# A change to a kernel

A Trainium2 kernel in Tile. Each change is traced through the code before it is run; then its result is given, and at the end why.

## The inputs

From the reference program:

~~~python
D_MODEL = 2048
BATCH = 1
SEQ = 256
DEPTH = 1
MIX_W = D_MODEL
DN_HEADS = 8
DN_HEAD_DIM = MIX_W // (2 * DN_HEADS)
DN_W = DN_HEADS * DN_HEAD_DIM
SB_HEADS = 8
SB_HEAD_DIM = MIX_W // (2 * SB_HEADS)
SB_W = SB_HEADS * SB_HEAD_DIM
CONV_K = 4
DN_CHUNK = 64
SB_BLOCK = 128
D_FF = ((8 * D_MODEL // 3 + 255) // 256) * 256
PLE_DIM = 256
RMS_EPS = 1e-6
L2_EPS = 1e-6
IN_SIZES = (DN_W, DN_W, DN_W, DN_W, DN_HEADS, DN_HEADS, SB_W, SB_W, SB_W)
IN_COLS = sum(IN_SIZES)
IN_SPLITS = tuple(int(s) for s in np.cumsum(IN_SIZES)[:-1])
kernel_name = "hybrid_deltanet_stickbreaking_macaron_block"
_drawn_inputs = setup_inputs
def setup_inputs(seed: int = 0) -> dict:
    key = jax.random.key(seed)
    ks = jax.random.split(key, 24)
    f32 = jnp.float32
    nrm = lambda k, shape, fan_in: jax.random.normal(k, shape, f32) * (fan_in ** -0.5)
    gain = lambda k, shape: 1.0 + 0.02 * jax.random.normal(k, shape, f32)
    dt = jnp.exp(jax.random.uniform(ks[20], (DEPTH, DN_HEADS), f32, np.log(1e-3), np.log(1e-1)))
    return {
        "x": jax.random.normal(ks[0], (BATCH, SEQ, D_MODEL), f32),
        "p": jax.random.normal(ks[1], (DEPTH, BATCH, SEQ, PLE_DIM), f32),
        "ffn1_norm": gain(ks[2], (DEPTH, D_MODEL)),
        "ffn1_w_gu": nrm(ks[3], (DEPTH, D_MODEL, 2 * D_FF), D_MODEL),
        "ffn1_w_down": nrm(ks[4], (DEPTH, D_FF, D_MODEL), D_FF),
        "mix_norm": gain(ks[5], (DEPTH, D_MODEL)),
        "w_in": nrm(ks[6], (DEPTH, D_MODEL, IN_COLS), D_MODEL),
        "dn_conv": nrm(ks[7], (DEPTH, CONV_K, 3 * DN_W), CONV_K),
        "dn_a_log": jnp.log(jax.random.uniform(ks[8], (DEPTH, DN_HEADS), f32, 1.0, 16.0)),
        "dn_dt_bias": dt + jnp.log(-jnp.expm1(-dt)),
        "dn_out_norm": gain(ks[9], (DEPTH, DN_HEAD_DIM)),
        "w_out": nrm(ks[10], (DEPTH, MIX_W, D_MODEL), MIX_W),
        "ffn2_norm": gain(ks[11], (DEPTH, D_MODEL)),
        "ffn2_w_gu": nrm(ks[12], (DEPTH, D_MODEL, 2 * D_FF), D_MODEL),
        "ffn2_w_down": nrm(ks[13], (DEPTH, D_FF, D_MODEL), D_FF),
        "ple_norm": gain(ks[14], (DEPTH, D_MODEL)),
        "ple_w_gate": nrm(ks[15], (DEPTH, D_MODEL, D_MODEL), D_MODEL),
        "ple_w_proj": nrm(ks[16], (DEPTH, PLE_DIM, D_MODEL), PLE_DIM),
        "final_norm": gain(ks[17], (D_MODEL,)),
    }
def setup_inputs(seed=0):
    import zlib
    import numpy as np
    out = dict(_drawn_inputs(seed))
    spreads = {}
    factors = {'ffn1_norm': 6.215,
     'mix_norm': 3.966,
     'dn_out_norm': 22.244,
     'ffn2_norm': 22.129,
     'ple_norm': 200.0,
     'final_norm': 22.538,
     'ple_w_gate': 30.872,
     'p': 8.0,
     'ple_w_proj': 8.0}
    for name, (base, spread) in spreads.items():
        noise = np.random.default_rng([zlib.crc32(name.encode()), seed]).standard_normal(out[name].shape)
        drawn = base * np.exp(spread * noise) if base else spread * noise
        out[name] = __import__('jax').numpy.asarray(drawn.astype(out[name].dtype))
    for name, factor in factors.items():
        out[name] = (out[name] * factor).astype(out[name].dtype)
    return out
~~~

## The kernel

This version passes the check below. Parts that the changes do not touch are left out, as marked.

~~~python
from contextlib import ExitStack
import numpy as np
import concourse.bass as bass
import concourse.tile as tile
from concourse import mybir
from concourse._compat import with_exitstack
from concourse.masks import make_identity
F32 = mybir.dt.float32
F32R = mybir.dt.float32r
AF = mybir.ActivationFunctionType
ALU = mybir.AluOpType
AX = mybir.AxisListType
P = 128
T = 256
D = 2048
DFF = 5632
NB = 512
KD = D // P
KF = DFF // P
H = 8
LEAD = 2
PARTS = ((0, 3), (3, 7), (7, 11))
NS = 4
NS_DOWN = tuple(3 if i1 - i0 == 4 else 2 for i0, i1 in PARTS)
W_IN_ORDER = (2, 0, 4, 3, 1, 5, 8, 10, 12, 9, 11, 13, 6, 7)
PLAIN = {"1": 2, "2": 1}
EPS = 1e-6
QSCALE = P ** -0.5
@with_exitstack
def block_kernel(ctx, tc, a, out):
    nc = tc.nc
    PSUM = bass.MemoryType.PSUM
    cp = ctx.enter_context(tc.tile_pool(name="cp", bufs=1))
    wp = ctx.enter_context(tc.tile_pool(name="wp", bufs=1))
    act = ctx.enter_context(tc.tile_pool(name="act", bufs=1))
    sm = ctx.enter_context(tc.tile_pool(name="sm", bufs=1))
    ps = ctx.enter_context(tc.tile_pool(name="ps", bufs=1, space=PSUM))
    def mm_ps(name):
        return ps.tile([P, NB], F32, tag="mm", name=name, bufs=4)
    def mx_ps(name):
        return ps.tile([P, NB], F32, tag="mx", name=name, bufs=4)
    lanes = Lanes(4)
    dr = ctx.enter_context(tc.tile_pool(name="dr", bufs=1, space=bass.MemoryType.DRAM))
    def weight_pair(src, pool=wp, bufs=3, parts=1):
        raw = wp.tile([P, 2, NB], F32, tag="raw", name="raw", bufs=4)
        hi = pool.tile([P, 2, NB], F32R, tag="whi", name="whi", bufs=bufs)
        lo = pool.tile([P, 2, NB], F32R, tag="wlo", name="wlo", bufs=bufs)
        for i in range(parts):
            j = slice(2 * i // parts, 2 * (i + 1) // parts)
            nc.sync.dma_start(out=raw[:, j, :], in_=src[:, j, :])
        for i in range(parts):
            j = slice(2 * i // parts, 2 * (i + 1) // parts)
            nc.scalar.copy(hi[:, j, :], raw[:, j, :])
            nc.vector.tensor_tensor(out=lo[:, j, :], in0=raw[:, j, :], in1=hi[:, j, :], op=ALU.subtract)
        return hi, lo
    order, split, done = [], [], [0, 0]
    def next_weights():
        ahead = max(1, min(LEAD, done[1] // 2))
        while done[0] < len(order):
            kind, src = order[done[0]]
            if kind != "load" and sum(k == kind for k, _ in split) > (ahead if kind == "pair" else 1):
                break
            done[0] += 1
            if kind == "load":
                src()
            elif kind == "sum":
                split.append((kind, next(src.sums)))
            else:
                split.append((kind, weight_pair(src, parts=2 if not done[1] and not split else 1)))
        done[1] += 1
        return split.pop(0)[1]
    def accumulate(outs, xs, nk):
        for g in range(nk // 2):
            whi, wlo = next_weights()
            for j in range(2):
                k = 2 * g + j
                xh, xl = xs(k)
                for t in range(2):
                    c = slice(t * P, (t + 1) * P)
                    st, sp = k == 0, k == nk - 1
                    nc.tensor.matmul(outs[t], xh[:, c], whi[:, j, :], start=st, stop=False)
                    nc.tensor.matmul(outs[t], xh[:, c], wlo[:, j, :], start=False, stop=False)
                    nc.tensor.matmul(outs[t], xl[:, c], whi[:, j, :], start=False, stop=sp)
            lanes.step()
    def products(ps_t, t, xs, ws, n):
        for g, (whi, wlo) in enumerate(ws):
            for j in range(2):
                k = 2 * g + j
                xh, xl = xs(k)
                c = slice(t * P, (t + 1) * P)
                nc.tensor.matmul(ps_t, xh[:, c], whi[:, j, n], start=k == 0, stop=False)
                nc.tensor.matmul(ps_t, xh[:, c], wlo[:, j, n], start=False, stop=False)
                nc.tensor.matmul(ps_t, xl[:, c], whi[:, j, n], start=False, stop=k == 2 * len(ws) - 1)
    zero = act.tile([P, NB], F32, tag="junk", name="zero", bufs=1)
    nc.vector.memset(zero[:, 0:P], 0.0)
    idle = mx_ps("idle")
    for _ in range(10):
        nc.tensor.matmul(idle[:, 0:P], zero[:, 0:P], zero[:, 0:P], start=True, stop=True)
    fill = sm.tile([P, 64], F32, tag="fill", name="fill")
    nc.gpsimd.memset(fill, 0.0)
    gains = cp.tile([P, 4, KD], F32, tag="gains", name="gains")
    nc.scalar.dma_start(out=gains, in_=a["gains"])
    h = act.tile([P, 2, D], F32, tag="h", name="h")
    ident = cp.tile([P, P], F32, tag="ident", name="ident")
    make_identity(nc, ident)
    mhalf = cp.tile([P, 2 * H], F32, tag="mhalf", name="mhalf")
    nc.vector.memset(mhalf, -0.5)
    warm = cp.tile([P, 16], F32, tag="warm", name="warm")
    nc.scalar.copy(warm, mhalf)
    def new_nT():
        hi = [act.tile([P, 4, T], F32R, tag="nTh", name="nTh", bufs=4) for _ in range(4)]
        lo = [act.tile([P, 4, T], F32R, tag="nTl", name="nTl", bufs=4) for _ in range(4)]
        return hi, lo
    def picker(hi, lo):
        return lambda k: (hi[k // 4][:, k % 4, :], lo[k // 4][:, k % 4, :])
    def split_scaled(hi, lo, src, gain):
        nc.scalar.activation(hi, src, AF.Copy, scale=gain)
        nc.vector.scalar_tensor_tensor(out=lo, in0=src, scalar=gain, in1=hi.bitcast(F32),
                                       op0=ALU.mult, op1=ALU.subtract)
    def transposed(src, dst=None):
        scr = dr.tile([P, 2, 4, P], F32, tag="scr", name="scr", bufs=2)
        tmp = [act.tile([P, 4, P], F32, tag="nat", name="tb", bufs=4) for _ in range(2)]
# ... lines 123 to 126 left out
        for t in range(2):
            nc.sync.dma_start(out=scr[:, t], in_=tmp[t])
        yield
        if dst is None:
            dst = [act.tile([P, 4, P], F32, tag="nat", name="tT", bufs=4) for _ in range(2)]
        for c in range(4):
            part = slice(32 * c, 32 * c + 32)
            if isinstance(dst, list):
                for t in range(2):
                    nc.sync.dma_start(out=dst[t][part], in_=scr[:, t, c, :].rearrange("(q x) i -> x q i", q=4))
            else:
                nc.sync.dma_start(out=dst[part], in_=scr[:, :, c, :].rearrange("(q x) t i -> x t q i", q=4))
        yield
        yield
        return dst
    def norm_block_behind(nT, which, j, tmp):
        hi, lo = nT
        yield
        tT = tmp()
        yield from transposed(lambda t: h[:, t, block(j)], tT)
        for kk in range(4):
            split_scaled(*(n[j][:, kk, :].rearrange("p (t q y) -> p (t q) y", t=2, q=4) for n in (hi, lo)),
                         tT[:, :, :, 32 * kk:32 * kk + 32].rearrange("p t q y -> p (t q) y"),
                         gains[:, which, 4 * j + kk:4 * j + kk + 1])
            if kk == 1:
                yield
    def norm_block(nT, which, j, tmp, lane=0):
        if j < 3:
            lanes.add(lane, norm_block_behind(nT, which, j, tmp))
            return
        hi, lo = nT
        for kk in range(2):
            tr = mx_ps("tr_n")
            for q in range(2):
                k = 4 * j + 2 * kk + q
                for t in range(2):
                    nc.tensor.transpose(tr[:, q * T + t * P:q * T + (t + 1) * P],
                                        h[:, t, k * P:(k + 1) * P], ident)
            for q in range(2):
                k = 4 * j + 2 * kk + q
                split_scaled(hi[j][:, 2 * kk + q, :], lo[j][:, 2 * kk + q, :],
                             tr[:, q * T:(q + 1) * T], gains[:, which, k:k + 1])
    def sumsq(stat, t, c, col):
        n = c.stop - c.start
        junk = act.tile([P, NB], F32, tag="junk", name="junk", bufs=1)
        nc.scalar.activation(junk[:, 0:n], h[:, t, c], AF.Square, accum_out=stat[:, t, col:col + 1])
    def block(j):
        return slice(j * NB, (j + 1) * NB)
    def new_stat():
        st = sm.tile([P, 2, 5], F32, tag="stat", name="stat", bufs=2)
        nc.vector.memset(st, 0.0)
        return st
    def rstd(stat, t=None):
        st, n = (stat, 2) if t is None else (stat[:, t:t + 1, :], 1)
        r = sm.tile([P, n], F32, tag="rstd", name="rstd", bufs=2)
        nc.vector.tensor_reduce(out=r, in_=st, axis=AX.X, op=ALU.add)
        nc.vector.tensor_scalar(out=r, in0=r, scalar1=1.0 / D, scalar2=EPS, op0=ALU.mult, op1=ALU.add)
        r2 = sm.tile([P, n], F32, tag="rstd2", name="rstd2", bufs=2)
        nc.gpsimd.tensor_tensor(out=r2, in0=r, in1=mhalf[:, 0:n], op=ALU.pow)
        return r2
    current, sides = [None], {}
    class Group:
        def __init__(self, kind, part, src, quarters, ns, bank, nb=0):
            self.kind, self.part, self.src, self.ns, self.nb, self.bank = kind, part, src, ns, nb, bank
            self.quarters, self.raw = quarters, {}
            self.last = part == len(PARTS) - 1
            self.banks = self.follower = None
            self.plain = [(b, g) for b in range(2) for g in range(ns, len(src[0]))]
            if kind == "dn" and nb == 0:
                self.plain.sort(key=lambda x: x[1] >= len(src[0]) - 2)
            self.sums = self.all_sums()
        def new_banks(self):
            new = mx_ps if self.bank else mm_ps
            self.banks = [new(x) for x in (("d0", "d1") * 2 if self.kind == "dn" else ("g0", "g1", "u0", "u1"))]
        def load(self, j, b):
            self.raw[j, b] = raw = current[0].tile([P, NS, NB], F32, tag=self.home[j, b], name="R")[:, 0:self.ns]
            self.queue.dma_start(out=raw, in_=self.quarters[b][j])
        def loads(self, last=None):
            free = [last.home[q] for q in ((0, 1), (1, 0), (0, 0), (1, 1))] if last else ["R0", "R1", "R2", "R3"]
            self.queue = nc.gpsimd if last else nc.sync
            use = (0, 0), (0, 1), (1, 1), (1, 0)
            self.home = dict(zip(use, free))
            return [("load", lambda q=q: self.load(*q)) for q in use]
        def all_sums(self):
            fp = current[0]
            def halved(j, b):
                w = self.raw[j, b]
                hi = fp.tile([P, NS, NB], F32R, tag="shi", name="shi", bufs=2)[:, 0:self.ns]
                lo = fp.tile([P, NS, NB], F32R, tag="slo", name="slo", bufs=2)[:, 0:self.ns]
                nc.scalar.copy(hi, w)
                nc.vector.tensor_tensor(out=lo, in0=w, in1=hi, op=ALU.subtract)
                return hi, lo
            def add(x, y):
                nc.vector.tensor_tensor(out=self.raw[x], in0=self.raw[x], in1=self.raw[y], op=ALU.add)
            def add_loaded(x, y):
                nc.gpsimd.dma_start(out=self.raw[x], in_=self.quarters[y[1]][y[0]], accum_op=ALU.add)
            for i, q in enumerate(((0, 0), (0, 0), (0, 0), (0, 1), (1, 0), (0, 0), (1, 1))):
                ws = halved(*q)
# ... lines 225 to 232 left out
        def product(self, i):
# ... lines 234 to 244 left out
            def add(out, x, op):
                part = act.tile([P, NB], F32, tag="nat", name="part", bufs=4)
                nc.scalar.copy(part, x)
                nc.vector.tensor_tensor(out=out, in0=out, in1=part, op=op)
# ... lines 249 to 254 left out
    def plan(n):
        def sources(name, blk):
            q, pairs = a[name + "q"][blk], a[name][blk]
            return [q[:, :, g, :].rearrange("j p n -> p j n") for g in range(q.shape[2])] + \
                [pairs[g] for g in range(pairs.shape[0])], q
        groups = []
        for p, (i0, i1) in enumerate(PARTS):
            for i in range(i0, i1):
                plain = PLAIN[n]
                if i < plain:
                    src = [([a[f"w_gu{n}0"][2 * i + b][g] for g in range(KD // 2)], None) for b in range(2)]
                else:
                    src = [sources("w_gu" + n, 2 * (i - plain) + b) for b in range(2)]
                groups.append(Group("gu", p, [x[0] for x in src], [x[1] for x in src], NS if i >= plain else 0,
                                    len(groups) % 2))
            for nb in (0, 2):
                src = [sources(f"w_down{n}{p}", nb + b) for b in range(2)]
                groups.append(Group("dn", p, [x[0] for x in src], [x[1] for x in src], NS_DOWN[p], len(groups) % 2, nb))
        if n == "1":
            groups[0].plain.sort(key=lambda x: x[1])
        made, carried = [], []
        for i, group in enumerate(groups):
            group.follower = follower = groups[i + 1] if i + 1 < len(groups) else None
            after = groups[i + 2] if i + 2 < len(groups) else None
            n_plain = len(group.plain)
            at, loads, carried = [], {0: carried}, []
            if follower is not None and follower.ns:
                first = 8 if not group.ns else 1 if group.kind == follower.kind else 2
                at = [min(first + j, n_plain - 1) for j in range(7)]
                if not group.ns:
                    loads.setdefault(max(at[0] - 5, 0), []).extend(follower.loads())
                if after is not None and after.ns:
                    *three, last = after.loads(follower)
                    for x, one in zip((4, 5, 6), three):
                        loads.setdefault(at[x], []).append(one)
                    carried = [last]
            todo = []
            for j, (b, g) in enumerate(group.plain):
# ... lines 293 to 302 left out
    order += [("pair", a["w_in"][blk][g]) for blk in W_IN_ORDER for g in range(KD // 2)]
    order += [("pair", a["w_out"][nb][g]) for nb in range(4) for g in range(KD // 2)]
    ffn_plan["2"] = plan("2")
    for nb in range(3):
        order += [("pair", a["w_pg"][nb][g]) for g in range(KD // 2)] + [("pair", a["w_pp"][nb])]
    order.append(("pair", a["w_pp"][3]))
    def halves(kind, his, los, ns, wait=0):
        for _ in range(wait):
            yield
        fp = current[0]
        sh = fp.tile([P, NS, 2, 2, P], F32R, tag="Sh", name="Sh")
        sl = fp.tile([P, NS, 2, 2, P], F32R, tag="Sl", name="Sl")
        def side(i, g):
            if i in (0, 4, 5):
                k, t = 2 * (g % 2) + (i > 0), i // 5
                c = slice(t * P, (t + 1) * P)
                return his[g // 2][:, k, c], los[g // 2][:, k, c]
            j, t = {1: (1, 1), 2: (0, 0), 3: (0, 1), 6: (1, 0)}[i]
            return sh[:, g, j, t, :], sl[:, g, j, t, :]
        sides[kind] = side
        for g0 in range(0, ns, 2):
            n = min(2, ns - g0)
            hi, lo = his[g0 // 2], los[g0 // 2]
            x = fp.tile([P, 2 * NB], F32, tag="sil", name="S")[:, 0:n * NB]
            nc.vector.tensor_tensor(out=x, in0=hi[:, 0:2 * n].bitcast(F32).rearrange("p k x -> p (k x)"),
                                    in1=lo[:, 0:2 * n].bitcast(F32).rearrange("p k x -> p (k x)"), op=ALU.add)
            xv = x.rearrange("p (g j t y) -> p g j t y", g=n, j=2, t=2)
            a11, a12, a21, a22 = (xv[:, :, j, t, :] for t in range(2) for j in range(2))
            for o, y, z, op in ((a22, a21, a22, ALU.subtract), (a21, a21, a11, ALU.subtract),
                                (a11, a22, a11, ALU.subtract), (a12, a11, a12, ALU.add)):
                nc.vector.tensor_tensor(out=o, in0=y, in1=z, op=op)
            sx = [y[:, g0:g0 + n].rearrange("p g j t y -> p (g j t y)") for y in (sh, sl)]
            nc.scalar.copy(sx[0], x)
            nc.vector.tensor_tensor(out=sx[1], in0=x, in1=sx[0], op=ALU.subtract)
            yield
    def ffn(n, nT, r, scale, next_norm, stat):
        xs = picker(*nT)
        late = callable(r)
        with tc.tile_pool(name="ffn", bufs=1) as fp:
            hTh, hTl = [], []
            def down_input(u, sil, th, tl, landing, back):
                for t in range(2):
                    nc.vector.scalar_tensor_tensor(out=sil[:, t, :], in0=u[t], scalar=r[:, t:t + 1], in1=sil[:, t, :],
                                                   op0=ALU.mult, op1=ALU.mult)
                yield
                tb = fp.tile([P, 4, 2, P], F32, tag="tT", name="tb")
                for t in range(2):
                    nc.vector.transpose(tb[:, :, t].rearrange("p c (j x) -> p c j x", j=4),
                                        sil[:, t, :].rearrange("p (j c x) -> p c j x", j=4, c=4))
                yield
                scr = dr.tile([P, 4, 2, P], F32, tag="scr2", name="scr2", bufs=2)
                nc.sync.dma_start(out=scr, in_=tb)
                for _ in range(landing):
                    yield
                tT = fp.tile([P, 4, 2, P], F32, tag="tT", name="tT")
                for c in range(4):
                    nc.sync.dma_start(out=tT[32 * c:32 * c + 32].rearrange("x q t i -> x q (t i)"),
                                      in_=scr[:, c].rearrange("(q x) t i -> x q (t i)", q=4))
                for _ in range(back):
                    yield
                for t in range(2):
                    hi, lo = (x[:, :, t * P:(t + 1) * P].rearrange("p j (q y) -> p q j y", q=4) for x in (th, tl))
                    tv = tT[:, :, t].rearrange("p q (j y) -> p q j y", j=4)
                    nc.scalar.copy(hi, tv)
                    nc.vector.tensor_tensor(out=lo, in0=tv, in1=hi, op=ALU.subtract)
            def gated(g):
                sil = fp.tile([P, 2, NB], F32, tag="sil", name="sil")
                for t in range(2):
                    nc.scalar.activation(sil[:, t, :], g[t], AF.Silu, scale=r[:, t:t + 1])
                return sil
            nxt = None
            current[0] = fp
            lanes.add(1, halves("gu", *nT, NS, 6 if late else 0))
            for group, todo in ffn_plan[n]:
                dn = group.kind == "dn"
                i0 = PARTS[group.part][0]
                if dn and group.nb and not group.last:
                    lanes.add(1, halves("gu", *nT, NS))
                elif not dn and group.follower.kind == "dn":
                    lanes.add(1, halves("dn", hTh[i0:], hTl[i0:], NS_DOWN[group.part]))
                if dn and group.last and nxt is None:
                    nxt = new_nT()
                if group.banks is None:
                    group.new_banks()
                for kind, one in todo:
# ... lines 388 to 391 left out
                    whi, wlo = next_weights()
                    for j in range(2):
                        k = 2 * g + j
                        xh, xl = picker(hTh, hTl)(2 * PARTS[group.part][0] * 2 + k) if dn else xs(k)
                        st, sp = not group.ns and k == 0, k == 2 * len(group.src[b]) - 1
                        for t in range(2):
                            c = slice(t * P, (t + 1) * P)
                            out = group.banks[2 * b + t]
                            nc.tensor.matmul(out, xh[:, c], whi[:, j, :], start=st, stop=False, skip_group_check=True)
                            nc.tensor.matmul(out, xh[:, c], wlo[:, j, :], start=False, stop=False, skip_group_check=True)
                            nc.tensor.matmul(out, xl[:, c], whi[:, j, :], start=False, stop=sp, skip_group_check=True)
                    lanes.step()
                    if g < len(group.src[b]) - 1:
                        continue
                    outs = group.banks[2 * b:2 * b + 2]
                    if dn:
                        nb = group.nb + b
                        for t in range(2):
                            hb = h[:, t, block(nb)]
                            nc.vector.scalar_tensor_tensor(out=hb, in0=outs[t], scalar=scale, in1=hb,
                                                           op0=ALU.mult, op1=ALU.add)
                            if group.last:
                                sumsq(stat, t, block(nb), nb)
                        if group.last:
                            norm_block(nxt, next_norm, nb, lambda x=("tT", "sil")[nb % 2]:
                                       fp.tile([P, 2, 4, P], F32, tag=x, name="tT"), nb % 2)
                            lanes.advance(nb % 2)
                    elif b == 0:
                        if not late:
                            sil = gated(outs)
                    else:
                        if late:
                            r = r()
                            sil = gated(group.banks[0:2])
                            late = False
                        th = fp.tile([P, 4, T], F32R, tag="hTh", name="hTh", bufs=max(i1 - i0 for i0, i1 in PARTS))
                        tl = fp.tile([P, 4, T], F32R, tag="hTl", name="hTl", bufs=max(i1 - i0 for i0, i1 in PARTS))
                        hTh.append(th)
                        hTl.append(tl)
                        i0, i1 = PARTS[group.part]
                        last = len(hTh) == i1
                        gen = down_input(outs, sil, th, tl, 2, (3 if i1 - i0 == 4 else 2) if last else 4)
                        next(gen)
                        lanes.add(0, gen)
                        if last:
                            lanes.advance(0)
                            lanes.advance(0)
        return nxt
    nT = new_nT()
    def load_x(k0):
        xp = act.tile([P, 2, T], F32, tag="nat", name="xT", bufs=4)
        if k0 == 0:
            nc.sync.dma_start(out=xp[:, 0, :], in_=a["xT"][:, 0, :])
            nc.scalar.dma_start(out=xp[:, 1, :], in_=a["xT"][:, 1, :])
        else:
            nc.sync.dma_start(out=xp, in_=a["xT"][:, k0:k0 + 2, :])
        for k in (k0, k0 + 1):
            split_scaled(nT[0][k // 4][:, k % 4, :], nT[1][k // 4][:, k % 4, :], xp[:, k - k0, :],
                         gains[:, 0, k:k + 1])
    stat = new_stat()
    r_first = []
    def first_loads():
        todo = [(t, j) for t in range(2) for j in range(4)]
        xs_at = {2 * k - 1 if k < 4 else k + 3: 2 * k for k in range(1, KD // 2)}
        for i in range(1, 16):
            if i in xs_at:
                load_x(xs_at[i])
            if 5 <= i < 13:
                t, j = todo[i - 5]
                nc.sync.dma_start(out=h[:, t, block(j)], in_=a["x"][t * P:(t + 1) * P, block(j)])
            if 7 <= i < 15:
                t, j = todo[i - 7]
# ... lines 464 to 466 left out
    load_x(0)
    lanes.add(0, first_loads())
    def r1():
        lanes.drain()
        return r_first[0]
    stat2 = new_stat()
# ... lines 473 to 475 left out
    stat = new_stat()
    nT = mixer(tc, nc, a, act, mm_ps, mx_ps, accumulate, picker, new_nT, norm_block, sumsq, block, lanes, transposed,
               nT, r, h, stat, ident, mhalf)
    r = rstd(stat)
# ... lines 480 to 482 left out
    with tc.tile_pool(name="fin", bufs=1) as fp:
        fg = fp.tile([P, D], F32, tag="fg", name="fg")
        nc.scalar.dma_start(out=fg, in_=a["final_norm"].broadcast_to([P, D]))
        ph = fp.tile([P, 2, T], F32R, tag="ph", name="ph")
        pl = fp.tile([P, 2, T], F32R, tag="pl", name="pl")
        def split_p():
            pT = act.tile([P, 2, T], F32, tag="nat", name="pT", bufs=4)
            nc.sync.dma_start(out=pT, in_=a["pT"])
            for _ in range(3):
                yield
            nc.scalar.copy(ph, pT)
            nc.vector.tensor_tensor(out=pl, in0=pT, in1=ph, op=ALU.subtract)
        lanes.add(2, split_p())
        stat = new_stat()
        hf = fp.tile([P, 2, D], F32, tag="hf", name="hf")
        xs = picker(*nT)
        def gated(e, gt, c, t, col):
            n = c.stop - c.start
            s = act.tile([P, NB], F32, tag="nat", name="sg", bufs=4)[:, 0:n]
            nc.scalar.activation(s, gt, AF.Sigmoid, scale=r[:, t:t + 1])
            nc.vector.tensor_tensor(out=s, in0=e, in1=s, op=ALU.mult)
            nc.vector.tensor_tensor(out=h[:, t, c], in0=h[:, t, c], in1=s, op=ALU.add)
            sumsq(stat, t, c, col)
            nc.vector.tensor_tensor(out=hf[:, t, c], in0=h[:, t, c], in1=fg[:, c], op=ALU.mult)
        def embed(nb):
            e = [mx_ps("e") for _ in range(2)]
            accumulate(e, lambda k: (ph[:, k, :], pl[:, k, :]), 2)
            return e
        for nb in range(3):
            gt = [mm_ps("gt") for _ in range(2)]
            accumulate(gt, xs, KD)
            e = embed(nb)
            for t in range(2):
                gated(e[t], gt[t], block(nb), t, nb)
        e = embed(3)
        ws = [weight_pair(a["w_pg"][3][g], fp, KD // 2) for g in range(KD // 2)]
        for t in range(2):
            n = NB >> t
            for i in range(NB // n):
                gt = mm_ps("gt")[:, 0:n]
                products(gt, t, xs, ws, slice(i * n, (i + 1) * n))
                gated(e[t][:, i * n:(i + 1) * n], gt, slice(3 * NB + i * n, 3 * NB + (i + 1) * n), t, 3 + i)
            rt = rstd(stat, t)
            for j in range(4):
                c = slice(j * NB, (j + 1) * NB)
                if j % 2:
                    nc.scalar.activation(hf[:, t, c], hf[:, t, c], AF.Copy, scale=rt)
                else:
                    nc.vector.tensor_scalar(out=hf[:, t, c], in0=hf[:, t, c], scalar1=rt, scalar2=None, op0=ALU.mult)
                nc.sync.dma_start(out=out[t * P:(t + 1) * P, c], in_=hf[:, t, c])
class Lanes:
    def __init__(self, n):
        self.q = [[] for _ in range(n)]
    def add(self, lane, gen):
        self.q[lane].append(gen)
    def advance(self, lane):
        if self.q[lane]:
            try:
                next(self.q[lane][0])
            except StopIteration:
                self.q[lane].pop(0)
    def step(self):
        for lane in range(len(self.q)):
            self.advance(lane)
    def drain(self):
        while any(self.q):
            self.step()
def mixer(tc, nc, a, act, mm_ps, mx_ps, accumulate, picker, new_nT, norm_block, sumsq, block, lanes, transposed,
          nT, r, h, stat, ident, mhalf):
    xs = picker(*nT)
    C64 = P // 2
    CONV, CHAIN, STICK, SYSTEM = 0, 1, 2, 3
    blocks = list(W_IN_ORDER)
    with tc.tile_pool(name="mix", bufs=1) as mp, \
            tc.tile_pool(name="dram", bufs=1, space=bass.MemoryType.DRAM) as dp:
        one = mp.tile([P, 1], F32, tag="one", name="one")
        nc.gpsimd.memset(one, 1.0)
        tri = mp.tile([P, P], F32, tag="tri", name="tri")
        nc.gpsimd.memset(tri, 1.0)
        nc.gpsimd.affine_select(out=tri, in_=tri, pattern=[[1, P]], compare_op=ALU.is_ge, fill=0.0,
                                base=0, channel_multiplier=-1)
        nc.gpsimd.memset(tri[0:C64, C64:P], 0.0)
        conv = mp.tile([P, 3 * H, 4], F32, tag="conv", name="conv")
        nc.scalar.dma_start(out=conv, in_=a["conv"])
        onorm = mp.tile([P, P], F32, tag="onorm", name="onorm")
        nc.scalar.dma_start(out=onorm, in_=a["dn_out_norm"].broadcast_to([P, P]))
        alog = mp.tile([P, H], F32, tag="alog", name="alog")
        nc.scalar.dma_start(out=alog, in_=a["a_log"].broadcast_to([P, H]))
        dtb = mp.tile([P, H], F32, tag="dtb", name="dtb")
        nc.scalar.dma_start(out=dtb, in_=a["dt_bias"].broadcast_to([P, H]))
        Z = mp.tile([P, H, P], F32, tag="Z", name="Z")
        nc.gpsimd.memset(Z, 0.0)
        X = mp.tile([P, H, C64], F32, tag="X", name="X")
        nc.gpsimd.memset(X, 0.0)
        def natural(blk):
            assert blk == blocks.pop(0)
            o = [mm_ps("pj") for _ in range(2)]
            accumulate(o, xs, KD)
            return o
        def to_sbuf(o, dst=None):
            res = []
            for t in range(2):
                s = dst[t] if dst else act.tile([P, NB], F32, tag="nat", name="nat", bufs=4)
                nc.scalar.activation(s, o[t], AF.Copy, scale=r[:, t:t + 1])
                res.append(s)
            return res
        def transpose_pair(nat, pr):
            tr = mx_ps("tr_p")
            for q in range(2):
                for t in range(2):
                    nc.tensor.transpose(tr[:, q * T + t * P:q * T + (t + 1) * P],
                                        nat[t][:, (2 * pr + q) * P:(2 * pr + q + 1) * P], ident)
            return tr
        def transpose4(name, src):
            tr = mx_ps(name)
            for c in range(4):
                nc.tensor.transpose(tr[:, c * P:(c + 1) * P], src(c), ident)
            return tr
        def bc(x):
            return x.rearrange("p (c o) -> p c o", o=1).broadcast_to([P, 4, P])
        def v3(x):
            return x.rearrange("p (c e) -> p c e", c=4)
        def s2(name):
            return mp.tile([P, NB], F32, tag="s2", name=name, bufs=4)
        def w4(name, dt=F32):
            return mp.tile([P, 4 * T], dt, tag="w4", name=name, bufs=6)
        def small(name):
            return mp.tile([P, 2, H], F32, tag=name, name=name)
        xa, beta, nbeta, g, tmp = small("xa"), small("beta"), small("nbeta"), small("g"), small("tmp")
        sB, eG, eT = small("sB"), small("eG"), small("eT")
        cs = mp.tile([P, 3, 2, H], F32, tag="cs", name="cs")
        gc, g1, g2 = cs[:, 0], cs[:, 1], cs[:, 2]
        decayed = []
        def decay_and_beta():
            wab = mp.tile([P, KD, 16], F32, tag="sol", name="wabr")
# ... lines 618 to 620 left out
            wpad = mp.tile([P, 4, P], F32R, tag="s2", name="wpad", bufs=4)
# ... lines 622 to 642 left out
            ab = mp.tile([P, 2, 16], F32, tag="ab", name="ab")
# ... lines 644 to 653 left out
            ea = mp.tile([P, H], F32, tag="ea", name="ea")
# ... lines 655 to 680 left out
        fill = mp.tile([P, 88], F32, tag="fill", name="fill")
        nc.gpsimd.memset(fill, 0.0)
        knq = [[mp.tile([P, 4, 2, P], F32, tag="kq", name="knq", bufs=4) for _ in range(2)] for _ in range(2)]
        kdec = [mp.tile([P, NB], F32, tag="kd", name="kdec", bufs=2) for _ in range(2)]
        vn_ = [w4("v").rearrange("p (t x) -> p t x", t=2) for _ in range(2)]
        rq = [mp.tile([P, 8], F32, tag="rq", name="rq", bufs=2) for _ in range(2)]
        ready = [0, 0]
        def rnorm(tr, ss, t):
            for c in range(4):
                junk = act.tile([P, NB], F32, tag="junk", name="junk", bufs=1)
                nc.scalar.activation(junk[:, 0:P], tr[:, c * P:(c + 1) * P], AF.Square,
                                     accum_out=ss[:, t * 4 + c:t * 4 + c + 1])
        def inv_sqrt(ss, dst):
            nc.vector.tensor_scalar(out=dst, in0=ss, scalar1=EPS, scalar2=None, op0=ALU.add)
            nc.gpsimd.tensor_tensor(out=dst, in0=dst, in1=mhalf[:, 0:8], op=ALU.pow)
        def conv_silu(nat, part, hg):
            y = mp.tile([P, 4 * T + P], F32, tag="cT", name="cT", bufs=4)[:, 0:4 * T]
# ... lines 698 to 709 left out
            if part == 0:
                yv = y.rearrange("p (c t x) -> p c t x", c=4, t=2)
                for t in range(2):
                    nc.scalar.activation(knq[hg][t][:, :, 1, :], yv[:, :, t, :], AF.Silu)
                src = lambda c, t: knq[hg][t][:, c, 1, :]
            else:
                nc.scalar.activation(y, y, AF.Silu)
                src = lambda c, t: y[:, c * T + t * P:c * T + (t + 1) * P]
            yield
            if (part, hg) == (1, 0):
                yield
            trs = [transpose4("tr_b", lambda c: src(c, t)) for t in range(2)]
            if part == 2:
                for t in range(2):
                    nc.scalar.copy(vn_[hg][:, t], trs[t])
            else:
                ss = mp.tile([P, 8], F32, tag="ss", name="ss", bufs=2)
                for t in range(2):
                    rnorm(trs[t], ss, t)
                if part == 0:
                    inv_sqrt(ss, rq[hg])
                else:
                    inv_sqrt(ss, ss)
                    yield
# ... lines 734 to 740 left out
                    for t in range(2):
                        tr = transpose4("tr_kn", lambda c: kns[t][:, c * P:(c + 1) * P])
                        nc.scalar.copy(knq[hg][t][:, :, 0, :], v3(tr))
            ready[hg] += 1
            yield
        def dn_block(part, hg):
            nat = to_sbuf(natural(2 * part + hg))
            lanes.add(CONV, conv_silu(nat, part, hg))
        o_nat = [mp.tile([P, 2, NB], F32, tag="onat", name="onat", bufs=2) for _ in range(2)]
        systems, solved, chain_done = {}, [False, False], [False, False]
        def system(hg):
            hs = slice(hg * 4, hg * 4 + 4)
            kq = knq[hg]
            while not decayed:
                yield
            dec = w4("dec").rearrange("p (t c i) -> p t c i", t=2, c=4)
            for t in range(2):
                gb = transpose4("gb", lambda c: gc[:, t, hg * 4 + c:hg * 4 + c + 1].broadcast_to([P, P]))
                for b, s in ((0, gc), (C64, sB)):
                    nc.vector.tensor_tensor(out=dec[:, t, :, b:b + C64], in0=v3(gb)[:, :, b:b + C64],
                                            in1=bc(s[:, t, hs])[:, :, 0:C64], op=ALU.subtract)
                nc.gpsimd.affine_select(out=dec[:, t], in_=dec[:, t], pattern=[[0, 4], [1, P]],
                                        compare_op=ALU.is_ge, fill=-1e30, base=0, channel_multiplier=-1)
                nc.scalar.activation(dec[:, t], dec[:, t], AF.Exp)
            yield
            yield
            while ready[hg] < 3:
                yield
            nc.vector.tensor_tensor(out=v3(kdec[hg]), in0=v3(kdec[hg]), in1=bc(eT[:, 0, hs]), op=ALU.mult)
            AT = w4("AT").rearrange("p (t c i) -> p t c i", t=2, c=4)
# ... lines 771 to 784 left out
            N = dec.rearrange("p t c i -> p (t c) i")
            sc = dp.tile([H, 4, 32, 32], F32, tag="sc", name="sc", bufs=2)
            for b in range(4):
                nc.sync.dma_start(out=sc[:, b].rearrange("x j i -> j x i"),
                                  in_=N[32 * b:32 * b + 32, :, 32 * b:32 * b + 32])
            while hg and not solved[0]:
                yield
            L = mp.tile([P, 4 * T], F32, tag="lt", name="L")
            nc.sync.dma_start(out=L, in_=sc.rearrange("x b j i -> (x b) (j i)")
                              .rearrange("q (o n) -> q o n", o=1).broadcast_to([32, 4, 1024]))
            sol = mp.tile([P, 8, 32], F32, tag="sol", name="sol")
            nc.sync.dma_start(out=sol, in_=a["eye32"].rearrange("(o g) n -> o g n", o=1).broadcast_to([32, 4, 256]))
            for _ in range(5):
                yield
            systems[hg] = AT, N, L, sol
        def chain(hg):
            hs = slice(hg * 4, hg * 4 + 4)
            kq, v, o = knq[hg], vn_[hg], o_nat[hg]
            while hg not in systems:
                yield
            AT, N, L, sol = systems[hg]
            nc.vector.memset(L[:, 0:1024:33], 1.0)
            Lv = L.rearrange("p (j i) -> p i j", j=32)
            for i in range(1, 32):
                pm = mp.tile([P, 8, 32], F32, tag="pm", name="pm")
# ... lines 810 to 814 left out
            sc2 = dp.tile([H, 4, 32, 32], F32, tag="sc2", name="sc2", bufs=2)
            nc.sync.dma_start(out=sc2.rearrange("x b (g c) i -> (x b g) (c i)", g=4),
                              in_=sol.rearrange("p c i -> p (c i)"))
            solved[hg] = True
            for b in range(4):
                nc.sync.dma_start(out=Z[32 * b:32 * b + 32, :, 32 * b:32 * b + 32],
                                  in_=sc2[:, b].rearrange("x m i -> m x i"))
            for _ in range(5):
# ... lines 823 to 856 left out
            def each(pst, lhs, rhs):
                for c in range(4):
                    cc = slice(c * P, (c + 1) * P)
                    nc.tensor.matmul(pst[:, cc], lhs(c), rhs[:, cc], start=True, stop=True)
            up = mx_ps("up")
            each(up, lambda c: Z[:, c, :], v[:, 0])
            u = s2("u")
            nc.vector.tensor_tensor(out=v3(u), in0=v3(up), in1=bc(beta[:, 0, hs]), op=ALU.mult)
            yield
            sp_ = mx_ps("sp")
            each(sp_, lambda c: kdec[hg][:, c * P:(c + 1) * P], u)
            S = s2("S")
            nc.scalar.copy(S, sp_)
            op0 = mx_ps("op0")
            each(op0, lambda c: AT[:, 0, c, :], u)
            nc.scalar.copy(o[:, 0], op0)
            yield
            ks = mx_ps("ks")
            each(ks, lambda c: kq[1][:, c, 0, :], S)
            R = s2("R")
            nc.vector.tensor_tensor(out=v3(R), in0=v3(ks), in1=bc(eG[:, 1, hs]), op=ALU.mult)
            nc.vector.tensor_tensor(out=R, in0=v[:, 1], in1=R, op=ALU.subtract)
            qs = mx_ps("qs")
            each(qs, lambda c: kq[1][:, c, 1, :], S)
            nc.vector.tensor_tensor(out=v3(o[:, 1]), in0=v3(qs), in1=bc(eG[:, 1, hs]), op=ALU.mult)
            yield
            vp = mx_ps("vp")
            each(vp, lambda c: Z[:, 4 + c, :], R)
            vn = s2("vn")
            nc.vector.tensor_tensor(out=v3(vn), in0=v3(vp), in1=bc(beta[:, 1, hs]), op=ALU.mult)
            yield
            op1 = mx_ps("op1")
            each(op1, lambda c: AT[:, 1, c, :], vn)
            nc.vector.tensor_tensor(out=o[:, 1], in0=op1, in1=o[:, 1], op=ALU.add)
            coef = mp.tile([P, 8], F32, tag="coef", name="coef", bufs=2)
# ... lines 892 to 895 left out
            nc.vector.tensor_scalar(out=coef, in0=coef, scalar1=QSCALE * QSCALE / P, scalar2=EPS,
                                    op0=ALU.mult, op1=ALU.add)
            nc.gpsimd.tensor_tensor(out=coef, in0=coef, in1=mhalf[:, 0:8], op=ALU.pow)
            yield
            yield
# ... lines 901 to 910 left out
        def sb_transposed(nat, dst, part, hg):
            if part == 0:
                parts = yield from transposed(lambda t: nat[t])
                qv = dst.rearrange("p (c t q y) -> p t q c y", c=4, t=2, q=4)
                for t in range(2):
                    nc.scalar.copy(qv[:, t], parts[t].rearrange("p q (c y) -> p q c y", c=4))
            else:
                yield from transposed(lambda t: nat[t], dst.rearrange("p (t q x) -> p t q x", t=2, q=4))
            sb_ready[hg] += 1
        def sb_block(part, hg):
            full = mp.tile([P, 4 * T], F32, tag="sb", name="sb", bufs=6)
            o = natural(8 + 2 * part + hg)
            (sq, sk, sv)[part].append(full)
            if part < 2:
                lanes.add(CONV, sb_transposed(to_sbuf(o), full, part, hg))
            else:
                to_sbuf(o, [full[:, t * NB:(t + 1) * NB] for t in range(2)])
                sb_ready[hg] += 1
        sbT = ([], [])
        def stick_a(hd):
# ... lines 931 to 936 left out
            st = mp.tile([P, 3, P + T], F32, tag="cT", name="st", bufs=4)
# ... lines 938 to 940 left out
            for x, fill in ((sg, 0.0), (om, 1.0)):
                xd = x.rearrange("p (b s) -> p b s", b=3)[:, 0:3:2, :]
                nc.gpsimd.affine_select(out=xd, in_=xd, pattern=[[0, 2], [-1, P]], compare_op=ALU.is_ge, fill=fill,
                                        base=-1, channel_multiplier=1)
            for b, w in ((0, P), (P, T)):
# ... lines 946 to 951 left out
        def stick_b(st):
            at = mx_ps("at")
            for b in range(3):
                nc.tensor.transpose(at[:, b * P:(b + 1) * P], st[:, 0, b * P:(b + 1) * P], ident)
            nc.scalar.copy(st[:, 1], at[:, 0:P + T])
        def stick_c(hd, st):
            hg, c = hd // 4, hd % 4
            aT = st[:, 1]
            o = mx_ps("so")
            nc.tensor.matmul(o[:, 0:T], sv[hg][:, c * P:(c + 1) * P], aT[:, 0:T], start=True, stop=False)
            nc.tensor.matmul(o[:, P:T], sv[hg][:, NB + c * P:NB + (c + 1) * P], aT[:, T:T + P], start=False, stop=True)
            hi, lo = sbT[0][hg][:, c, :], sbT[1][hg][:, c, :]
            nc.scalar.copy(hi, o[:, 0:T])
            nc.vector.tensor_tensor(out=lo, in0=o[:, 0:T], in1=hi, op=ALU.subtract)
        def stick():
            while not chain_done[0] or 1 not in systems:
                yield
            for part in range(2):
                sbT[part].append(mp.tile([P, 4, T], F32R, tag="kq", name="sbT", bufs=4))
# ... lines 971 to 984 left out
        def gate(y, hg):
# ... lines 986 to 989 left out
            yT = mp.tile([P, 4 * T + P], F32, tag="cT", name="yT", bufs=4)[:, 0:4 * T] \
                .rearrange("p (t q x) -> p t q x", t=2, q=4)
            yield from transposed(lambda t: y[t], yT)
            if hg == 0:
                th, tl = (mp.tile([P, 4 * T], F32R, tag="sb", name="dnT", bufs=6)
                          .rearrange("p (c x) -> p c x", c=4) for _ in range(2))
            else:
                th, tl = (mp.tile([P, 4, T], F32R, tag="kq", name="dnT", bufs=4) for _ in range(2))
# ... lines 998 to 1014 left out
        for hg in range(2):
            zp = natural(6 + hg)
            y = [act.tile([P, NB], F32, tag="nat", name="zg", bufs=4) for _ in range(2)]
# ... lines 1018 to 1020 left out
        nxt = new_nT()
        def pick(k):
            oT, hg = ((dnT, 0), (sbT, 0), (sbT, 1), (dnT, 1))[k // 4]
            while len(oT[0]) <= hg or oT is sbT and lanes.q[STICK]:
                lanes.step()
            return oT[0][hg][:, k % 4, :], oT[1][hg][:, k % 4, :]
        for nb in range(4):
# ... lines 1028 to 1033 left out
            norm_block(nxt, 2, nb, lambda: mp.tile([P, 4 * T + P], F32, tag="cT", name="tT", bufs=4)[:, 0:4 * T]
                       .rearrange("p (t q x) -> p t q x", t=2, q=4))
    return nxt
def _blocks(w, cols=NB):
    k, n = w.shape
    return np.ascontiguousarray(w.reshape(k // 256, 2, P, n // cols, cols).transpose(3, 0, 2, 1, 4))
def _parted(m, name, b, ns):
    m[name + "q"] = np.ascontiguousarray(b[:, :ns].transpose(0, 3, 2, 1, 4))
    m[name] = np.ascontiguousarray(b[:, ns:])
# ... lines 1043 to 1052 left out
        nb = DFF // NB
# ... lines 1054 to 1057 left out
        for p, (i0, i1) in enumerate(PARTS):
# ... lines 1059 to 1074 left out
def kernel(**inputs):
# ... lines 1076 to 1079 left out
    for name, v in _layout(inputs).items():
        arrays[f"in_{name}"] = v
        aps[name] = nc.dram_tensor(f"in_{name}", v.shape, mybir.dt.from_np(v.dtype), kind="ExternalInput").ap()
    out = nc.dram_tensor("out_dram", (T, D), F32, kind="ExternalOutput").ap()
# ... lines 1084 to 1088 left out
~~~

## The check

Each version is built for the chip and then run in the instruction-level simulator with its race detector on. The run must end, and the outputs must be finite and agree with the reference within bounds. A version can fail by a data race, a semaphore race, a deadlock, NaN or inf, wrong values, a read of memory that it has not written, or a refusal by the build. The simulator fills memory that was never written with NaN and refuses most reads of bytes that still belong to an earlier tile. Tile gives a tile its slot at its first write; tiles of one tag take their slots in the order in which the code first writes them, while other ready work may be reordered; a deadlock over slots is found when the kernel is built.

## Change 1, to the kernel above

~~~diff
--- before.py
+++ after.py
@@ -340,7 +340,7 @@
         late = callable(r)
         with tc.tile_pool(name="ffn", bufs=1) as fp:
             hTh, hTl = [], []
-            def down_input(u, sil, th, tl, landing, back):
+            def down_input(u, sil, th, tl, steps):
                 for t in range(2):
                     nc.vector.scalar_tensor_tensor(out=sil[:, t, :], in0=u[t], scalar=r[:, t:t + 1], in1=sil[:, t, :],
                                                    op0=ALU.mult, op1=ALU.mult)
@@ -349,16 +349,13 @@
                 for t in range(2):
                     nc.vector.transpose(tb[:, :, t].rearrange("p c (j x) -> p c j x", j=4),
                                         sil[:, t, :].rearrange("p (j c x) -> p c j x", j=4, c=4))
-                yield
                 scr = dr.tile([P, 4, 2, P], F32, tag="scr2", name="scr2", bufs=2)
-                nc.sync.dma_start(out=scr, in_=tb)
-                for _ in range(landing):
-                    yield
+                nc.gpsimd.dma_start(out=scr, in_=tb)
                 tT = fp.tile([P, 4, 2, P], F32, tag="tT", name="tT")
                 for c in range(4):
-                    nc.sync.dma_start(out=tT[32 * c:32 * c + 32].rearrange("x q t i -> x q (t i)"),
-                                      in_=scr[:, c].rearrange("(q x) t i -> x q (t i)", q=4))
-                for _ in range(back):
+                    nc.gpsimd.dma_start(out=tT[32 * c:32 * c + 32].rearrange("x q t i -> x q (t i)"),
+                                        in_=scr[:, c].rearrange("(q x) t i -> x q (t i)", q=4))
+                for _ in range(steps):
                     yield
                 for t in range(2):
                     hi, lo = (x[:, :, t * P:(t + 1) * P].rearrange("p j (q y) -> p q j y", q=4) for x in (th, tl))
@@ -413,9 +410,8 @@
                             if group.last:
                                 sumsq(stat, t, block(nb), nb)
                         if group.last:
-                            norm_block(nxt, next_norm, nb, lambda x=("tT", "sil")[nb % 2]:
-                                       fp.tile([P, 2, 4, P], F32, tag=x, name="tT"), nb % 2)
-                            lanes.advance(nb % 2)
+                            norm_block(nxt, next_norm, nb, lambda: fp.tile([P, 2, 4, P], F32, tag="tT", name="tT"))
+                            lanes.advance(0)
                     elif b == 0:
                         if not late:
                             sil = gated(outs)
@@ -430,11 +426,11 @@
                         hTl.append(tl)
                         i0, i1 = PARTS[group.part]
                         last = len(hTh) == i1
-                        gen = down_input(outs, sil, th, tl, 2, (3 if i1 - i0 == 4 else 2) if last else 4)
+                        gen = down_input(outs, sil, th, tl, (4 if i1 - i0 == 4 else 3) if last else 10)
                         next(gen)
+                        lanes.finish(0)
                         lanes.add(0, gen)
                         if last:
-                            lanes.advance(0)
                             lanes.advance(0)
         return nxt
     nT = new_nT()
@@ -543,6 +539,9 @@
                 self.q[lane].pop(0)
     def step(self):
         for lane in range(len(self.q)):
+            self.advance(lane)
+    def finish(self, lane):
+        while self.q[lane]:
             self.advance(lane)
     def drain(self):
         while any(self.q):
~~~

### Trace

1. Hunks in order.
 - `down_input` takes `steps` in place of `landing, back`.
 - The yield between the vector transposes and the `scr` DMA goes, as do the `landing` yields. The DMAs move from `nc.sync` to `nc.gpsimd`. Buffers: `tb` and `tT` (tag "tT", one slot of 4 x 2 x 128 x 4 = 4096 bytes per partition) and `scr2` (DRAM, `bufs=2`).
 - `norm_block` in the last down groups always uses tag "tT" and lane 0; tag "sil" and lane 1 drop out. `lanes.advance(0)` replaces `lanes.advance(nb % 2)`.
 - The call passes 3 or 4 steps for the last tile of a part and 10 otherwise; `lanes.finish(0)` is new; one `advance(0)` goes.
 - `Lanes.finish` is new.

2. Are the moved DMAs legal? `tb`, `scr` and `tT` are all F32, so there is no cast, and they lie in SBUF or DRAM, not PSUM. The Trainium skill's page on DMA lets GpSimd issue plain copies. Each `tT` DMA writes 32 partitions x 4 runs of 256 floats, about 128 descriptors, which is small. Legal.

3. Does `tT` read `scr` before it has landed? The same skill page says that two DMAs on one queue are not ordered and that the completion semaphore must be waited on. The removed yields were only tracing distance; they emitted no wait. `scr` is a pool tile written by `dma_start(out=scr, in_=tb)` and read by the four that follow, so a RAW edge with a semaphore is generated. `tT` shares one slot with `tb`, so its first write waits until the DMA that reads `tb` has finished. Slot order is tb, tT, tb, tT, as the code writes them. Closed by the tracked accesses.

4. Advances per ordinary tile. `next(gen)` runs the multiply. Advance 1 runs the transposes and all DMAs and stops at the first of 10 yields; advance 10 is at the tenth; advance 11 writes `th` and `tl`. The old split came at advance 8. A gate/up group with `ns` = 4 has 2 x (8 - 4) = 8 plain items, hence 8 printed steps; the split is then not yet emitted at group end, and `lanes.finish(0)` emits it there.

5. Does `halves("dn", hTh[i0:], ...)` read an unwritten `th`? It is added at the start of the last gate/up group of a part.
 - Part 0, `ns` 2: it reads `his[0]` = th0. For n = "2", group 0 is plain (16 items) and group 1 has 8; th0's generator is finished at the end of group 1 by `finish`. Written.
 - Part 1, `ns` 3: it reads th3 and th4. th4's generator starts at the end of gu4 and is finished at the end of gu5; `halves` starts in gu6. Written.
 - Part 2 has the same counts as part 1. No unwritten read.

6. The last tile of a part. `finish` empties lane 0, so the generator is at the head. One `advance(0)` emits transposes and DMAs (yield 1).
 - Four-tile part, `steps` = 4: steps 1 to 3 reach yield 4, and step 4 splits. The down plain list for nb = 0 sorts to g = 3,4,5 for both b (6 items), then 6,7. The last th is k 12 to 15, that is g 6 and 7, first read at item 6. Step 4 precedes it.
 - Three-tile part, `steps` = 3: split at step 3; four items (g 2,3 twice) come before g 4,5. In order.
 The earlier ths of the part are split by `finish` at the latest, before item 0.

7. Tag "sil": `gated`'s tile is last read by the transposes, now and before in advance 1. `step` visits lane 0 before lane 1, so the "S" tile of `halves` in lane 1 comes after that read. For the last tile, the explicit `advance(0)` emits the transposes. Order of first writes holds.

8. Can `finish(0)` spin for ever? It advances lane 0 alone. Lane 0 in `ffn` holds `down_input`, `norm_block_behind` and, in the first pass, `first_loads`, which `r1` has drained by then. None printed polls another lane's state. `th` tiles have four slots; th4's split is emitted after the part 0 down groups that read th0, so no slot cycle appears.

9. Norm blocks in one lane. Printed yields per generator: one at the start, then in `transposed` one after the scr DMAs and two after the dst DMAs, and one at kk == 1: six advances, more if the left-out lines of `transposed` yield. First last-part down group (10 items): N0 is added after item 7 and gets a1; items 8, 9 give a2, a3; N1 is added and the extra advance gives N0 a4. Second group: items 0, 1 give a5, a6 and end N0; items 2 to 4 give N1 a1 to a3; N2 is added and the extra advance gives N1 a4; items 5, 6 end N1; items 7 to 9 give N2 a1 to a3; the extra advance gives a4. Tag "tT" is used strictly one generator after another, so the single slot does not cross.

10. What is left: N2's a5 and a6, the `split_scaled` reads of `tT`, fall after `with tc.tile_pool(name="ffn")` has closed, unless an unseen line steps more. With the old two lanes, N2 took a2 to a6 at items 5 to 9. Do those late splits come before the readers of `nTh[2]`? If nothing drains between, the mixer's `accumulate` steps after each pair: step 1 gives a5 (k = 8, 9), step 2 gives a6 (k = 10, 11), and k = 8 is first read at pair 4. One more hidden yield per generator would leave a3 to a7, landing at step 4 for k = 8, 9 and step 5 for k = 10, 11, still just ahead of pairs 4 and 5. So values are in order.

11. Do the late reads of `tT` meet another tile's bytes? The mixer opens a pool whose tiles may take those bytes. A tile's release depends on all of its accessors and is generated after tracing, so a new tile in those bytes waits for the splits; the splits depend only on `tT`, gains and free nTh and nTl slots, not on the mixer, so no cycle is visible. Lines 473 to 475 may drain as well; they are left out. This rests on release by accessor.

12. GpSimd's neighbours: quarter loads, `accum_op` DMAs and pow share its queue. The added DMAs wait on vector transposes emitted earlier, and each load follows the sums that free its R slot. A starved SWDGE only delays them.

13. Weighing: tile order, slots and DRAM ordering close by tracked accesses. The riskiest new access is N2's read of `tT` past the pool's end, closed by the release that waits on every accessor. The forecast is a pass, with a leftover risk there.

Verdict before the run: it passes the check (chance of passing: 64 in 100).

### Result

The version passed the check.

## Why change 1 passed

A near version deadlocked:

~~~text
DeadlockException: Deadlock detected!
Tile S_10494 (needed by I-10495, InstTensorTensor from kernel.py::327) is waiting for a slot of tag 'sil' of pool 'ffn' (bufs=1); all of that tag's slots are held by sil_10297.
Tile R_10637 (needed by I-10638, InstDMACopy from kernel.py::203) is waiting for a slot of tag 'R2' of pool 'ffn' (bufs=1); all of that tag's slots are held by R_10364.
Tile R_10697 (needed by I-10698, InstDMACopy from kernel.py::203) is waiting for a slot of tag 'R3' of pool 'ffn' (bufs=1); all of that tag's slots are held by R_10322.
[cut]
~~~

From that version to this one:

~~~diff
--- before.py
+++ after.py
@@ -341,10 +341,9 @@
         with tc.tile_pool(name="ffn", bufs=1) as fp:
             hTh, hTl = [], []
-            def down_input(u, sil, th, tl, before, behind):
+            def down_input(u, sil, th, tl, steps):
                 for t in range(2):
                     nc.vector.scalar_tensor_tensor(out=sil[:, t, :], in0=u[t], scalar=r[:, t:t + 1], in1=sil[:, t, :],
                                                    op0=ALU.mult, op1=ALU.mult)
-                for _ in range(before):
-                    yield
+                yield
                 tb = fp.tile([P, 4, 2, P], F32, tag="tT", name="tb")
                 for t in range(2):
@@ -357,5 +356,5 @@
                     nc.gpsimd.dma_start(out=tT[32 * c:32 * c + 32].rearrange("x q t i -> x q (t i)"),
                                         in_=scr[:, c].rearrange("(q x) t i -> x q (t i)", q=4))
-                for _ in range(behind):
+                for _ in range(steps):
                     yield
                 for t in range(2):
@@ -428,9 +427,10 @@
                         i0, i1 = PARTS[group.part]
                         last = len(hTh) == i1
-                        gen = down_input(outs, sil, th, tl, *((0, 4 if i1 - i0 == 4 else 3) if last else (2, 7)))
+                        gen = down_input(outs, sil, th, tl, (4 if i1 - i0 == 4 else 3) if last else 10)
+                        next(gen)
+                        lanes.finish(0)
+                        lanes.add(0, gen)
                         if last:
-                            lanes.finish(0, 2)
-                        next(gen)
-                        lanes.add(2 * (len(hTh) % 2), gen)
+                            lanes.advance(0)
         return nxt
     nT = new_nT()
@@ -541,8 +541,7 @@
         for lane in range(len(self.q)):
             self.advance(lane)
-    def finish(self, *lanes):
-        for lane in lanes:
-            while self.q[lane]:
-                self.advance(lane)
+    def finish(self, lane):
+        while self.q[lane]:
+            self.advance(lane)
     def drain(self):
         while any(self.q):
~~~

The most fragile place is the single slot of tag "sil". `gated` fills it, `down_input` reads it last in the vector transposes, and `halves` writes its "S" tile under the same tag. The transposes must run before that write.

In the passing version, `next(gen)` emits the multiply, `lanes.finish(0)` clears older generators, and one `yield` stands before the transposes. The first lane 0 advance therefore emits them. `step` visits lane 0 before lane 1, where `halves("dn", ...)` waits, so the reader precedes S. For a part's last tile, `lanes.advance(0)` emits them at once.

The near version had `for _ in range(before): yield` with before = 2 for tiles that were not last, in lane 0 or 2. Its transposes came at the second step. `halves("dn", ...)`, added at the start of a part's last gate/up group, wrote S at the first. The message agrees: `S_10494`, written by the tensor_tensor of `halves`, waits for 'sil', "held by sil_10297".

The rule is that one tag's tiles are first written in code order, and a slot frees only after all accessors. The first half is in the check's text; the second is how a tile's release is generated, and the message agrees with it. The R2 and R3 waits likely hang on S through the sums. The message is cut, so why the transposes could not be reordered ahead is not printed.

On a chip. No chip run of this version is shown, and a pass in the simulator leaves that open.

The trace in hindsight. Step 5 decided it: th0's generator is finished at the end of group 1 by `finish`, before `halves` reads th0. That is the ordering the near version broke in the second `ffn`: th0's split, in lane 2, came after the read by `halves` in lane 1. Step 13 nevertheless named N2's read past the pool's end as the riskiest access, not this one.

The recount of the split holds: advance 11 against 8 before.

If N2's splits do fall after the pool has closed, the pass agrees, for the build and the simulator, with step 11's guess that the release waits for the late accessors; the printed code does not settle whether they do. Steps 9 and 10 rest on left-out lines of `transposed` and on possible hidden steps or drains; the pass shows the outcome, not those counts.

To carry over. When generators sharing a one-slot tag are moved between lanes or given other yields, count at which step each tile's last reader is emitted, and compare it with the step and lane order of the tag's next first write.
